# A change to a kernel

A Trainium2 kernel in raw Bass. Each change is traced through the code before it is run; then its result is given, and at the end why.

## The inputs

From the reference program:

~~~python
D_MODEL = 1024
BATCH = 1
SEQ = 2048
DEPTH = 1
HEAD_DIM = 64
NSA_HEADS = 8
NSA_KV_GROUPS = 2
NSA_GROUP_SIZE = NSA_HEADS // NSA_KV_GROUPS
CMP_BLOCK = 32
CMP_STRIDE = 16
CMP_HIDDEN = 128
SEL_BLOCK = 64
SEL_TOPK = 8
WINDOW = 512
NSA_Q_BLOCK = 64
FORCED_SCORE = 1e9
DIFF_HEADS = 4
DIFF_Q_BLOCK = 128
MOE_GROUPS = 4
EXPERTS_PER_GROUP = 4
N_EXPERTS = MOE_GROUPS * EXPERTS_PER_GROUP
MOE_TOPK = 2
EXPERT_FF = D_MODEL // 8
RMS_EPS = 1e-6
SUBLN_EPS = 1e-5
NEG_INF = -1e30
N_ALIBI_HEADS = NSA_HEADS + DIFF_HEADS
NSA_Q_COLS = NSA_HEADS * HEAD_DIM
NSA_KV_COLS = NSA_KV_GROUPS * HEAD_DIM
NSA_GATE_COLS = 3 * NSA_HEADS
DIFF_QK_COLS = DIFF_HEADS * 2 * HEAD_DIM
DIFF_V_COLS = DIFF_HEADS * 2 * HEAD_DIM
IN_COLS = NSA_Q_COLS + 6 * NSA_KV_COLS + NSA_GATE_COLS + 2 * DIFF_QK_COLS + DIFF_V_COLS + 2 * D_MODEL
kernel_name = 'hybrid_nsa_diffattn_hier_moe'
_drawn_inputs = setup_inputs
def setup_inputs(seed: int = 0) -> dict:
    key = jax.random.key(seed)
    ks = jax.random.split(key, 24)
    D, L, HD = D_MODEL, DEPTH, HEAD_DIM
    def nrm(k, shape, scale):
        return jax.random.normal(k, shape, jnp.float32) * scale
    def gain(k, shape):
        return 1.0 + 0.02 * jax.random.normal(k, shape, jnp.float32)
    return {
        'x': nrm(ks[0], (BATCH, SEQ, D), 1.0),
        'norm1_g': gain(ks[1], (L, D)),
        'w_in': nrm(ks[2], (L, D, IN_COLS), D ** -0.5),
        'cmp_pe': nrm(ks[3], (L, 2, CMP_BLOCK, HD), 0.02),
        'cmp_w1': nrm(ks[4], (L, 2, CMP_BLOCK * HD, CMP_HIDDEN), (CMP_BLOCK * HD) ** -0.5),
        'cmp_b1': nrm(ks[5], (L, 2, CMP_HIDDEN), 0.02),
        'cmp_w2': nrm(ks[6], (L, 2, CMP_HIDDEN, HD), CMP_HIDDEN ** -0.5),
        'cmp_b2': nrm(ks[7], (L, 2, HD), 0.02),
        'diff_lambda': nrm(ks[8], (L, 4, HD), 0.1),
        'diff_subln_g': gain(ks[9], (L, 2 * HD)),
        'w_branch_a': nrm(ks[10], (L, NSA_HEADS * HD, D), (NSA_HEADS * HD) ** -0.5),
        'w_branch_b': nrm(ks[11], (L, DIFF_HEADS * 2 * HD, D), (DIFF_HEADS * 2 * HD) ** -0.5),
        'w_out': nrm(ks[12], (L, D, D), D ** -0.5),
        'norm2_g': gain(ks[13], (L, D)),
        'router_grp_w': nrm(ks[14], (L, D, MOE_GROUPS), D ** -0.5),
        'router_grp_b': nrm(ks[15], (L, MOE_GROUPS), 0.01),
        'router_exp_w': nrm(ks[16], (L, D, MOE_GROUPS, EXPERTS_PER_GROUP), D ** -0.5),
        'router_exp_b': nrm(ks[17], (L, MOE_GROUPS, EXPERTS_PER_GROUP), 0.01),
        'exp_w_gate': nrm(ks[18], (L, N_EXPERTS, D, EXPERT_FF), D ** -0.5),
        'exp_w_up': nrm(ks[19], (L, N_EXPERTS, D, EXPERT_FF), D ** -0.5),
        'exp_w_down': nrm(ks[20], (L, N_EXPERTS, EXPERT_FF, D), EXPERT_FF ** -0.5),
        'final_norm_g': gain(ks[21], (D,)),
    }
def setup_inputs(seed=0):
    import zlib
    import numpy as np
    out = dict(_drawn_inputs(seed))
    spreads = {}
    factors = {'cmp_pe': 22.096,
     'cmp_b1': 8.0,
     'cmp_b2': 5.906,
     'diff_subln_g': 3.529,
     'router_grp_b': 64.0,
     'router_exp_b': 21.008,
     'final_norm_g': 7.514,
     'norm2_g': 3.836}
    for name, (base, spread) in spreads.items():
        noise = np.random.default_rng([zlib.crc32(name.encode()), seed]).standard_normal(out[name].shape)
        drawn = base * np.exp(spread * noise) if base else spread * noise
        out[name] = __import__('jax').numpy.asarray(drawn.astype(out[name].dtype))
    for name, factor in factors.items():
        out[name] = (out[name] * factor).astype(out[name].dtype)
    return out
~~~

## The kernel

This version passes the check below. Parts that the changes do not touch are left out, as marked.

~~~python
from contextlib import contextmanager
import numpy as np
from concourse.alu_op_type import AluOpType
D = 1024
T = 2048
P = 128
HD = 64
DT = D // P
NT = T // P
NCH = T // 512
NSA_HEADS, GROUPS, PAIRS = 8, 2, 4
DIFF_HEADS = 4
N_ALIBI = NSA_HEADS + DIFF_HEADS
CMP_BLOCK, CMP_STRIDE, CMP_HIDDEN = 32, 16, 128
NCMP = (T - CMP_BLOCK) // CMP_STRIDE + 1
SEL_BLOCK, SEL_TOPK, WINDOW = 64, 8, 512
# ... lines 17 to 23 stand in the diff
LAM_INIT = 0.8 - 0.6 * float(np.exp(-0.3 * 0))
V_SEL, V_WIN, V_GATE, V_DIFF = 0, 128, 256, 280
VCOLS = 280 + 512
# ... lines 27 to 41 left out
def norm_and_v_projection(nc, d, ident, half, xnT, sums, w, w_in, spilled, v_stored):
# ... lines 43 to 47 left out
    HALF, HK, HC, RING = NT // 2, DT // 2, VCOLS // 2, 6
    USED = (0, 2, 1, 5, 4, 6, 7)
    with ExitStack() as ctx:
# ... lines 51 to 56 left out
        stat = ctx.enter_context(nc.sbuf_tensor("p1_stat", [P, 2, 4], fp32))
# ... lines 58 to 64 left out
        x_t = d["x"].rearrange("(n p) d -> n p d", p=P)
# ... lines 66 to 77 left out
        def _(sp):
            def load(m):
                sp.dma_start(xin[:, m % 2, :], x_t[tile(m)]).then_inc(x_in[m % 2], 16)
            def store(q):
                for t, n in ((1, 6), (0, 7)):
                    sp.wait_ge(summed, 7 * q + n)
# ... lines 84 to 120 left out
        def _(pool):
            def root(m):
                pool.wait_ge(var_ready, m + 1)
                nc.gpsimd.tensor_tensor(stat[:, m % 2, 2:3], stat[:, m % 2, 1:2], half[:, 0:1], ALU.pow).then_inc(rstd_ready, 1)
# ... lines 125 to 140 left out
        def _(dve):
            def scale(m):
# ... lines 143 to 147 left out
                nc.vector.tensor_scalar(stat[:, b, 1:2], stat[:, b, 0:1], 1.0 / D, RMS_EPS, ALU.mult, ALU.add).then_inc(var_ready, 1)
                dve.wait_ge(rstd_ready, m + 1)
# ... lines 150 to 171 left out
            def add(q, to, i, other, after=0):
                dve.wait_ge(made, 7 * q + i + 1)
                if after:
                    dve.wait_ge(summed, 7 * q + after)
                nc.vector.tensor_tensor(to, pv[(7 * q + i) % RING][:, 0:HC], other, ALU.add).then_inc(summed, 1)
# ... lines 177 to 214 left out
        def _(pe):
# ... lines 216 to 222 left out
            def product(q, i):
# ... lines 224 to 226 left out
                tokens, weights = ((b11, a11), (b21, a12), (t2, s2), (t1, s1), (t3, s3), (b22, s4), (t4, a22))[i]
# ... lines 228 to 240 left out
                if n >= RING:
# ... lines 242 to 244 left out
                    else:
                        pe.wait_ge(summed, 7 * before + USED[j])
# ... lines 247 to 259 left out
def t_projection(nc, d, xnT, sums, w, w_in, spilled, v_stored):
# ... lines 261 to 265 left out
    HK, HT, QK, QT, UNITS = DT // 2, T // 2, DT // 4, 256, 8
# ... lines 267 to 272 left out
    with ExitStack() as ctx:
        sem = ctx.enter_context(phase_semaphores(nc, [*w_in, *spilled, *v_stored]))
        sb = lambda name, shape: ctx.enter_context(nc.sbuf_tensor("p2_" + name, shape, fp32))
# ... lines 276 to 279 left out
        spare = sb("spare", [P, 2, 512])
        qscale = sb("qscale", [P, PAIRS])
        bank = [[ctx.enter_context(nc.psum_tensor(f"p2_{n}{b}", [P, 512], fp32)) for n in "abc"] for b in range(2)]
# ... lines 283 to 294 left out
        tokens = [xnT[:, 0:HK, 0:HT], sums[1][:], xnT[:, HK:DT, 0:HT], sums[2][:], sums[0][:], xnT[:, HK:DT, HT:T], sums[3][:]]
# ... lines 296 to 323 left out
        def wait_place(eng, n):
# ... lines 325 to 329 left out
            else:
                slot, use = final_block(u, *{0: (0, 0), 1: (1, 1), 3: (1, 0)}[i])
                if use:
                    eng.wait_ge(stored[slot], 16 * use)
        @block.sync
        def _(sp):
# ... lines 336 to 338 left out
            def store(u, half, cols):
# ... lines 340 to 346 left out
                slot = final_block(u, half, cols)[0]
# ... lines 348 to 403 left out
        def _(pe):
# ... lines 405 to 410 left out
            def product(n, k):
                to = bank[n % 2][{1: 0, 6: 0, 7: 0, 4: 0, 5: 1, 3: 1, 2: 2}[k]]
# ... lines 413 to 492 left out
        def _(dve):
# ... lines 494 to 512 left out
            def combine(n):
# ... lines 514 to 525 left out
                if i == 4:
                    slot, use = final_block(u, 0, 1)
# ... lines 528 to 582 left out
def compress(nc, d, s, sem):
# ... lines 584 to 589 left out
    NJ = CMP_BLOCK // 2
    span = CMP_STRIDE * (NCMP - 1) + 1
    with ExitStack() as ctx:
# ... lines 593 to 601 left out
        spread = ctx.enter_context(nc.sbuf_tensor("c_spread", [P, NJ, CMP_HIDDEN], fp32))
# ... lines 603 to 621 left out
        hid_ready = sem("c_hid_ready")
# ... lines 623 to 655 left out
        def _(pe):
# ... lines 657 to 664 left out
            def add_rows(v):
                pe.wait_ge(pe_w1_ready, v + 1)
                if v == 1:
                    pe.wait_ge(bias_ready, 1)
                nc.tensor.matmul(pb[:, v:v + 1], pe_w1[:, v, :], ones[:], start=True, stop=True).then_inc(pb_ready, 1)
# ... lines 670 to 716 left out
def compressed_attention(nc, d, s, sem):
# ... lines 718 to 736 left out
    with ExitStack() as ctx:
        sb = lambda name, shape: ctx.enter_context(nc.sbuf_tensor("a_" + name, shape, fp32))
        prob = [sb(f"prob{k}", [P, GROUPS, 4, P]) for k in range(4)]
        gated = [sb(f"gated{k}", [P, GROUPS, 4, P]) for k in range(2)]
# ... lines 741 to 895 left out
        def _(dve):
            count = [0]
            def link(op):
                count[0] += 1
                op.then_inc(chain, 1)
                dve.wait_ge(chain, count[0])
# ... lines 902 to 917 left out
            def gate(n):
# ... lines 919 to 921 left out
                total, rate, weight = (stat[:, n % 4, k] for k in (2, 3, 4))
# ... lines 923 to 1034 left out
def copiers(flats, segs, cycles, seg_cycle):
# ... lines 1036 to 1038 left out
    row = 0
    for n, (_, _, _, _, nb, _) in enumerate(segs):
# ... lines 1041 to 1043 left out
        if n + 1 == len(segs) or segs[n + 1][0:3] != segs[n][0:3]:
            exping[c + 1] = exping.get(c + 1, 0) + GROUPS * (row * P + 400)
            row = 0
# ... lines 1047 to 1060 left out
def sparse_attention(nc, d, s):
# ... lines 1062 to 1092 left out
    with ExitStack() as ctx:
        sb = lambda name, shape: ctx.enter_context(nc.sbuf_tensor("b_" + name, shape, fp32))
# ... lines 1095 to 1110 left out
        masked, scores_ready, scaled, max_ready, exp_done, inverted, rate_ready, turned, dve_copied, act_copied, \
            used, out_done, half_summed, y_ready = (nc.alloc_semaphore("b_" + n) for n in (
# ... lines 1113 to 1115 left out
        def slot(u, branch, j):
# ... lines 1117 to 1123 left out
        def _(sp):
            def load(k):
                sp.wait_ge(scores_ready, GROUPS * (last_seg[(last_unit[k - 2], "W")] + 1))
                load_queries(sp, d, s, k)
                sp.wait_ge(scaled, GROUPS * (last_seg[(last_unit[k - 2], "S")] + 1))
                load_distances(sp, d, s, k)
# ... lines 1130 to 1191 left out
        def _(pe):
# ... lines 1193 to 1210 left out
            def turn(f):
                u, kind, kb, tiles = flats[f]
# ... lines 1213 to 1231 left out
            def values(f):
                u, kind, kb, tiles = flats[f]
# ... lines 1234 to 1255 left out
        def _(act):
# ... lines 1257 to 1264 left out
            def copy(f):
                u, kind, _, tiles = flats[f]
# ... lines 1267 to 1286 left out
        def _(dve):
            def scale(n, g):
# ... lines 1289 to 1298 left out
                if branch == "S":
                    at = sel_at(u // PAIRS) + k0 * P
                    away = sel[:, j, g, at:at + nb * P]
                    to = slot(u, branch, j)[:, g, k0 * P:(k0 + nb) * P]
                else:
                    at = k0 * P + WINDOW - t * P
                    away = wdist[:, at:at + nb * P]
                    to = slot(u, branch, j)[:, g, 0:nb * P]
# ... lines 1307 to 1320 left out
            def copy(f):
                u, kind, _, tiles = flats[f]
# ... lines 1323 to 1351 left out
def differential_attention(nc, d, s):
# ... lines 1353 to 1389 left out
    with ExitStack() as ctx:
        sb = lambda name, shape: ctx.enter_context(nc.sbuf_tensor("d_" + name, shape, fp32))
# ... lines 1392 to 1408 left out
        bias_ready, scores_ready, scaled, max_ready, exp_done, inverted, ratio_ready, combined, turned, \
            copied, used, out_done, squared, lam_step, lam_exp, rms_step = (nc.alloc_semaphore("d_" + n) for n in (
# ... lines 1411 to 1602 left out
def transpose_branches(nc, d, s):
# ... lines 1604 to 1610 left out
    with ExitStack() as ctx:
# ... lines 1612 to 1614 left out
        var_ready, rstd_ready, normed, b_turned = (nc.alloc_semaphore("t_" + n) for n in ("var_ready", "rstd_ready", "normed", "b_turned"))
# ... lines 1616 to 1636 left out
        def _(pool):
            pool.wait_ge(var_ready, 1)
            nc.gpsimd.tensor_tensor(rstd[:], var[:], s.half[:, 0:1].to_broadcast([P, NT]), ALU.pow).then_inc(rstd_ready, 1)
        @block.vector
        def _(dve):
            def normalize():
                dve.wait_ge(rstd_ready, 1)
# ... lines 1644 to 1646 left out
            nc.vector.tensor_scalar(var[:], s.ssq[:, :, LAST], 1.0 / P, SUBLN_EPS, ALU.mult, ALU.add).then_inc(var_ready, 1)
# ... lines 1648 to 1681 left out
def merge_branches(nc, d, s):
    from concourse import mybir
    from contextlib import ExitStack
    fp32 = mybir.dt.float32
    ALU = mybir.AluOpType
    ACT = mybir.ActivationFunctionType
    NS, OUT_RING, SUMS_FROM = len(MERGE_STEPS), 4, 2 * DT
# ... lines 1689 to 1698 stand in the diff
        def _(sp):
            for n, (c, m) in enumerate(MERGE_STEPS):
                sp.wait_ge(gated, n + 1)
                if n + GATE_RING < NS:
                    load_gates(sp, d, s, n + GATE_RING)
                sp.wait_ge(summed, n + 1)
# ... lines 1705 to 1715 left out
        def _(pe):
            for n, (c, m) in enumerate(MERGE_STEPS):
# ... lines 1718 to 1722 left out
                if n >= 2:
                    pe.wait_ge(gated, n - 1)
# ... lines 1725 to 1727 left out
                mm.then_inc(y_ready, 1)
        @block.scalar
        def _(act):
            for n in range(NS):
                act.wait_ge(s.gates_in[n % GATE_RING], 32 * (n // GATE_RING + 1))
                x = s.gates_T[:, n % GATE_RING]
                nc.scalar.activation(x, x, ACT.Sigmoid).then_inc(sig_ready, 1)
        @block.vector
        def _(dve):
            HK = DT // 2
# ... lines 1738 to 1746 left out
            for n in range(NS):
                dve.wait_ge(y_ready, n + 1)
                dve.wait_ge(sig_ready, n + 1)
                if n >= 2:
                    dve.wait_ge(summed, n - 1)
                for k in range(2):
                    op = nc.vector.tensor_tensor(part[:, n % 2, k, :], s.gates_T[:, n % GATE_RING, k, :], ps[n % 2][k][:], ALU.mult)
                op.then_inc(gated, 1)
                if n >= SUMS_FROM and n - SUMS_FROM < 4:
# ... lines 1756 to 1772 stand in the diff
    fp32 = mybir.dt.float32
    ALU = mybir.AluOpType
    ACT = mybir.ActivationFunctionType
    NR = NG + NG * NE
    NP, HK, RING = NT // 2, DT // 2, 5
    USED = (0, 1, 2, 3, 5, 6, 7)
    RESULTS = ((2, 0, 0), (5, 1, 1), (6, 0, 1), (7, 1, 0))
    with ExitStack() as ctx:
        sem = ctx.enter_context(phase_semaphores(nc))
        sb = lambda name, shape: ctx.enter_context(nc.sbuf_tensor("o_" + name, shape, fp32))
# ... lines 1783 to 1786 left out
        x, h, xg = sb("x", [P, 2, D]), sb("h", [P, 2, D]), sb("xg", [P, 2, D])
# ... lines 1788 to 1795 left out
        h_stored = [sem(f"o_h_stored{b}") for b in range(2)]
        xg_stored = [sem(f"o_xg_stored{b}") for b in range(2)]
        const_in, ss_ready, made, kept_first, summed, added, ss_done, var_ready, rstd_ready, scaled, xg_ready, turned, xgT_ready, \
# ... lines 1799 to 1805 stand in the diff
            return slice(half * 512, (half + 1) * 512)
        def at(b, half):
            return [(t, c) for _, t, c in RESULTS].index((b, half)) + 1
        @block.sync
        def _(sp):
            def load_x(k):
                for b in range(2):
                    sp.dma_start(x[:, b, :], x_t[2 * k + b]).then_inc(x_in[b], 16)
# ... lines 1814 to 1816 left out
            for n, (k, b) in enumerate(tiles):
                sp.wait_ge(added, 4 * k + max(at(b, 0), at(b, 1)))
                sp.dma_start(h_t[n], h[:, b, :]).then_inc(h_stored[b], 16)
                if b == 1:
# ... lines 1821 to 1824 left out
                    for c in range(2):
                        sp.wait_ge(xg_ready, n + c)
                        sp.dma_start(xg_t[n - 1 + c], xg[:, c, :]).then_inc(xg_stored[c], 16)
# ... lines 1828 to 1830 left out
        def token_sums(engine, eng, k):
# ... lines 1832 to 1836 left out
            engine.tensor_tensor(s1, a21, a22, ALU.add).then_inc(ss_ready, 1)
            eng.wait_ge(ss_ready, 4 * k + 1)
            engine.tensor_tensor(s2, s1, a11, ALU.subtract).then_inc(ss_ready, 1)
            engine.tensor_tensor(s3, a11, a21, ALU.subtract).then_inc(ss_ready, 1)
            eng.wait_ge(ss_ready, 4 * k + 3)
            engine.tensor_tensor(s4, a12, s2, ALU.subtract).then_inc(ss_ready, 1)
        @block.gpsimd
        def _(pool):
            def residual(k, m):
                n, b, half = RESULTS[m]
                pool.wait_ge(x_in[b], 16 * (k + 1))
                pool.wait_ge(summed, 7 * k + n)
                y = h[:, b, columns(half)]
                nc.gpsimd.tensor_tensor(y, y, x[:, b, columns(half)], ALU.add).then_inc(added, 1)
            def root(k, b):
                pool.wait_ge(var_ready, 2 * k + b + 1)
                nc.gpsimd.tensor_tensor(stat[:, b, 2:3], stat[:, b, 1:2], s.half[:, 0:1], ALU.pow).then_inc(rstd_ready, 1)
            pool.wait_ge(ss_ready, 4)
# ... lines 1855 to 1863 left out
        def _(pe):
            def product(k, i):
# ... lines 1866 to 1869 left out
                tokens, weights = ((a11, b11), (s2, t2), (a12, b21), (s3, t3), (s1, t1), (s4, b22), (a22, t4))[i]
# ... lines 1871 to 1873 left out
                if i == 1:
                    pe.wait_ge(ss_ready, 4 * k + 4)
                if n == 1:
                    pe.wait_ge(s.ts_ready, 4)
                if n >= RING:
# ... lines 1879 to 1881 left out
                    else:
                        pe.wait_ge(summed, 7 * before + USED[j])
# ... lines 1884 to 1917 left out
        def _(act):
            def squares(k, b):
                act.wait_ge(added, 4 * k + max(at(b, 0), at(b, 1)))
# ... lines 1921 to 1923 left out
            def scale(k, b):
                act.wait_ge(rstd_ready, 2 * k + b + 1)
# ... lines 1926 to 1928 left out
                nc.scalar.activation(xg[:, b, :], h[:, b, :], ACT.Copy, scale=stat[:, b, 2:3]).then_inc(scaled, 1)
            def keep(k):
                act.wait_ge(made, 7 * k + 1)
                if k >= 2:
                    act.wait_ge(summed, 7 * (k - 2) + 2)
# ... lines 1934 to 1953 left out
        def _(dve):
            def sums(k):
                p1, u2, u3, u4 = (kept[:, k % 2, m, :] for m in range(4))
                c11, c12, c21, c22 = (h[:, m // 2, columns(m % 2)] for m in range(4))
                def add(out, i, other, after=0):
                    dve.wait_ge(made, 7 * k + i + 1)
                    if after:
                        dve.wait_ge(summed, 7 * k + after)
                    nc.vector.tensor_tensor(out, ps[(7 * k + i) % RING][:], other, ALU.add).then_inc(summed, 1)
# ... lines 1963 to 1976 left out
            def variance(k, b):
                dve.wait_ge(ss_done, 2 * k + b + 1)
                nc.vector.tensor_scalar(stat[:, b, 1:2], stat[:, b, 0:1], 1.0 / D, RMS_EPS, ALU.mult, ALU.add).then_inc(var_ready, 1)
            def apply_gain(k, b):
                dve.wait_ge(scaled, 2 * k + b + 1)
                nc.vector.tensor_tensor(xg[:, b, :], xg[:, b, :], gain[:], ALU.mult).then_inc(xg_ready, 1)
# ... lines 1983 to 1999 left out
ROUTE_CONST = ("before", "tokens", "steps_of", "lane", "tile_doubles", "tile_numbers")
def load_experts(eng, d, s, g):
    eng.dma_start(s.wgu[g % 2][:], d["w_gu"][g]).then_inc(s.gu_in[g], 16)
def load_down(eng, d, s, g):
    eng.dma_start(s.wd[:, g % 3 * NE * D:(g % 3 + 1) * NE * D], d["w_down"][g]).then_inc(s.d_in[g], 16)
def fetch(nc, pool, d, s, b, tokens, number):
    import concourse.bass as bass
    nc.gpsimd.tensor_copy(s.now[b][:], tokens).then_inc(s.index_ready, 1)
    pool.wait_ge(s.index_ready, number)
    pool.sem_inc(s.fetched, 1)
    nc.gpsimd.indirect_dma_start(s.x[b][:], None, d["xg"], bass.IndirectOffsetOnAxis(ap=s.now[b][:], axis=0)).then_inc(s.gathered[b], 16)
def choose_experts(nc, d, s):
    from concourse import mybir
    from contextlib import ExitStack
    fp32, i32 = mybir.dt.float32, mybir.dt.int32
# ... lines 2015 to 2018 left out
    with ExitStack() as ctx:
        sem = ctx.enter_context(phase_semaphores(nc))
        def sb(name, shape):
            return ctx.enter_context(nc.sbuf_tensor("r_" + name, shape, fp32))
        ones = sb("ones", [P, P])
        constants = [sb(n, [P, k]) for n, k in zip(ROUTE_CONST, (P, NT, NT, P, MAXT + 1, MAXT + 1))]
        before, tokens, steps_of, lane, doubles, numbers = constants
# ... lines 2026 to 2036 left out
        bounds, at_least, at_least_g = sb("bounds", [P, NX]), sb("at_least", [P, MAXT, NX]), sb("at_least_g", [P, MAXT, NG])
        expert, group_of, third, local = (sb(n, [P, MAXT]) for n in ("expert", "group_of", "third", "local"))
        place, masked = sb("place", [P, NT, NX]), sb("masked", [P, NT, NX])
        slot = sb("slot", [P, NT, 2])
# ... lines 2041 to 2047 stand in the diff
        const_in, chain, exp_ready, group_ready, counted, hot_ready, table_ready, index_copied = (
            sem("r_" + n) for n in ("const_in", "chain", "exp_ready", "group_ready", "counted", "hot_ready", "table_ready", "index_copied"))
# ... lines 2050 to 2059 left out
        def _(pool):
            pool.wait_ge(index_copied, 1)
# ... lines 2062 to 2083 left out
        def _(dve):
            count = [0]
            def link(op):
                count[0] += 1
                op.then_inc(chain, 1)
                dve.wait_ge(chain, count[0])
# ... lines 2090 to 2104 left out
            dve.sem_inc(exp_ready, 1)
# ... lines 2106 to 2122 left out
            dve.sem_inc(group_ready, 1)
            link(nc.vector.tensor_tensor(w2[:], v2[:], v1[:], ALU.subtract))
            dve.wait_ge(exp_ready, 2)
            dve.sem_inc(exp_ready, 1)
# ... lines 2127 to 2136 left out
            wide_sum, step = (ahead, other), 1
            while step < NT:
# ... lines 2139 to 2141 left out
                wide_sum, step = (b, a), 2 * step
# ... lines 2143 to 2170 left out
            nc.vector.tensor_tensor(tile_hot[:].rearrange("p t k n -> p (t k) n"), hi.unsqueeze(2).to_broadcast([P, 2 * NT, MAXT]),
                                    numbers[:, 0:MAXT].unsqueeze(1).to_broadcast([P, 2 * NT, MAXT]), ALU.is_equal)
            link(nc.vector.scalar_tensor_tensor(out=lo, in0=hi, scalar=-float(P), in1=slots, op0=ALU.mult, op1=ALU.add))
            for c in range(NCH):
                ts = slice(4 * c, 4 * c + 4)
                hot = tile_hot[:, ts].rearrange("p t k n -> p (t k) n")
                nc.vector.tensor_tensor(lo_hot[:, ts].rearrange("p t k n -> p (t k) n"), lane[:].unsqueeze(1).to_broadcast([P, 8, P]),
                                        lane_of[:, ts].rearrange("p t k -> p (t k)").unsqueeze(2).to_broadcast([P, 8, P]), ALU.is_equal)
                nc.vector.tensor_tensor(put[:, ts, :, 1].rearrange("p t k n -> p (t k) n"), hot,
                                        weight[:, ts].rearrange("p t k -> p (t k)").unsqueeze(2).to_broadcast([P, 8, MAXT]), ALU.mult)
# ... lines 2181 to 2190 stand in the diff
                                         base[:, 0:NG].unsqueeze(1).to_broadcast([P, MAXT, NG]), ALU.is_ge))
            link(nc.vector.tensor_reduce(expert[:], at_least[:], AX.X, ALU.add))
            link(nc.vector.tensor_reduce(group_of[:], at_least_g[:], AX.X, ALU.add))
            link(nc.vector.scalar_tensor_tensor(out=local[:], in0=group_of[:], scalar=-float(NE), in1=expert[:], op0=ALU.mult, op1=ALU.add))
            link(nc.vector.tensor_scalar(local[:], local[:], float(NE - 1), None, ALU.add))
            nc.vector.tensor_copy(s.pick[:, 0:MAXT], local[:])
            link(nc.vector.tensor_scalar(third[:], group_of[:], float(NG), -3.0 * NE, ALU.is_equal, ALU.mult))
# ... lines 2198 to 2200 left out
def experts(nc, d, s):
# ... lines 2202 to 2204 left out
    fp32, i32 = mybir.dt.float32, mybir.dt.int32
# ... lines 2206 to 2208 left out
    with ExitStack() as ctx:
        def sb(name, shape, dt=fp32):
            return ctx.enter_context(nc.sbuf_tensor("e_" + name, shape, dt))
        def register_ends(eng):
            return [eng.value_load(s.first[0:1, g:g + 1], min_val=g, max_val=MAXT // 2 - 1) for g in range(NG + 1)]
        x, xT = s.x, sb("xT", [P, DT, P])
        act_out, hid, hidT = sb("act", [P, FF]), sb("hid", [P, FF]), sb("hidT", [P, P])
        y = [sb(f"y{b}", [P, D]) for b in range(2)]
        pgu = ctx.enter_context(nc.psum_tensor("e_pgu", [P, 2 * FF], fp32))
        px = [ctx.enter_context(nc.psum_tensor(f"e_px{k}", [P, 4, P], fp32)) for k in range(2)]
# ... lines 2219 to 2230 stand in the diff
            for g in range(1, NG):
                if g == 1:
                    sp.wait_ge(x_turned, 1)
                else:
                    sp.wait_ge(group_done, g - 1)
                load_experts(sp, d, s, g)
                if g == 1:
                    load_down(sp, d, s, 1)
# ... lines 2239 to 2257 stand in the diff
            ends = register_ends(pe)
            def turn_x(i, b):
                pe.wait_ge(gathered[b], 16 * i + 16)
                for dt in range(DT):
                    mm = nc.tensor.transpose(px[dt // 4][:, dt % 4, :], x[b][:, dt * P:(dt + 1) * P], s.ident[:])
                mm.then_inc(x_turned, 1)
            def down(i, b):
                at = pe.value_load(s.down[0:1, bass.ds(2 * i + b, 1)], min_val=0, max_val=3 * NE - 1)
                pe.wait_ge(hidT_ready, 2 * i + b + 1)
                pe.wait_ge(y_copied, 4 * i + 2 * b + 2)
                for c in range(2):
                    mm = nc.tensor.matmul(py[c][:], hidT[:], s.wd[:, bass.ds(at * D + c * 512, 512)], start=True, stop=True)
                mm.then_inc(y_ready, 1)
            pe.wait_ge(cleared, 1)
            turn_x(0, 0)
            for g in range(NG):
                pe.wait_ge(s.gu_in[g], 16)
                pe.wait_ge(s.d_in[g], 16)
                with pe.Fori(ends[g], ends[g + 1]) as i:
                    for b in range(2):
                        at = pe.value_load(s.pick[0:1, bass.ds(2 * i + b, 1)], min_val=0, max_val=NE - 1)
                        pe.wait_ge(xT_ready, 4 * i + 2 * b + 2)
# ... lines 2280 to 2282 left out
                        mm.then_inc(gu_ready, 1)
                        turn_x(i + b, 1 - b)
                        down(i, b)
                        pe.wait_ge(hid_ready, 2 * i + b + 1)
                        nc.tensor.transpose(ph[:], hid[:], s.ident[:]).then_inc(hid_turned, 1)
                pe.wait_ge(hid_turned, 2 * ends[g + 1])
                pe.sem_inc(group_done, 1)
            down(ends[NG], 0)
        @block.scalar
        def _(act):
            ends = register_ends(act)
            def copy_x(n):
                act.wait_ge(x_turned, n + 1)
# ... lines 2296 to 2305 stand in the diff
                    act.wait_ge(gu_ready, 2 * i + b + 1)
                    nc.scalar.activation(act_out[:], pgu[:, 0:FF], ACT.Silu).then_inc(silu_done, 1)
# ... lines 2308 to 2323 stand in the diff
            def copy_x(n):
                dve.wait_ge(x_turned, n + 1)
# ... lines 2326 to 2332 stand in the diff
                for b in range(2):
                    n = 2 * i + b
                    dve.wait_ge(silu_done, n + 1)
                    nc.vector.scalar_tensor_tensor(out=hid[:], in0=act_out[:], scalar=s.weight[:, bass.ds(n, 1)], in1=pgu[:, FF:2 * FF],
                                                   op0=ALU.mult, op1=ALU.mult).then_inc(hid_ready, 1)
                    copy_x(n + 1)
                    dve.wait_ge(hid_turned, n + 1)
                    nc.vector.tensor_copy(hidT[:], ph[:]).then_inc(hidT_ready, 1)
# ... lines 2341 to 2411 stand in the diff
                    normalize(t - 1)
            normalize(NT - 1)
class OnChip:
    pass
def program(nc, d, out):
    from concourse import mybir
    from contextlib import ExitStack
    fp32 = mybir.dt.float32
    d["projT"] = nc.dram_tensor("projT", [2 * T_GATE, P, T], fp32, kind="Internal").ap()
    d["qkT"], d["gT"] = d["projT"][0:T_GATE], d["projT"][T_GATE:2 * T_GATE]
    d["later"] = nc.dram_tensor("later_tokens", [7, P, DT // 2, 512], fp32, kind="Internal").ap()
    d["vsw"] = nc.dram_tensor("vsw_spill", [P, NT, V_DIFF], fp32, kind="Internal").ap()
    d["vd"] = nc.dram_tensor("vd_spill", [P, NT, DIFF_HEADS * P], fp32, kind="Internal").ap()
# ... lines 2425 to 2433 stand in the diff
        s = OnChip()
        s.ident = sb(ctx, "ident", [P, P])
        s.half = sb(ctx, "half", [P, 1])
        const_in = nc.alloc_semaphore("const_in")
# ... lines 2438 to 2455 left out
        with ExitStack() as attention:
# ... lines 2457 to 2508 left out
            with ExitStack() as merge:
                s.yaT = sb(merge, "yaT", [P, 4, T])
                s.ybT = sb(merge, "ybT", [P, 4, T])
# ... lines 2512 to 2514 left out
                s.w_merge_in = [nc.alloc_semaphore(f"w_merge_in{m}") for m in range(DT)]
                s.gates_in = [nc.alloc_semaphore(f"gates_in{b}") for b in range(GATE_RING)]
# ... lines 2517 to 2526 stand in the diff
        s.wd = sb(ctx, "wd", [P, 3 * NE * D])
        s.x = [sb(ctx, f"e_x{b}", [P, D]) for b in range(2)]
        s.now = [sb(ctx, f"e_now{b}", [P, 1], mybir.dt.int32) for b in range(2)]
# ... lines 2530 to 2537 left out
def lay_out(inputs):
# ... lines 2539 to 2557 left out
    row = lambda n: np.ascontiguousarray(np.broadcast_to(f(n).reshape(1, -1), (P, D)))
    r["w_out"] = np.ascontiguousarray(tiled(f("w_out")[0]))
    r["norm2_row"], r["final_row"] = row("norm2_g"), row("final_norm_g")
    r["w_router"] = np.ascontiguousarray(tiled(np.concatenate([f("router_grp_w")[0], f("router_exp_w")[0].reshape(D, -1)], 1)))
    br = np.concatenate([f("router_grp_b")[0], f("router_exp_b")[0].reshape(-1)])
    r["b_router"] = np.ascontiguousarray(np.broadcast_to(br, (P, br.size)))
    wg = np.stack([f("exp_w_gate")[0], f("exp_w_up")[0]])
    wg = wg.reshape(2, NG, NE, DT, P, FF).transpose(1, 4, 2, 3, 0, 5)
# ... lines 2566 to 2572 stand in the diff
    r["tile_doubles"], r["tile_numbers"] = row_of(2 * n), row_of(n)
    nj = CMP_BLOCK // 2
    r["cmp_pe"] = np.ascontiguousarray(f("cmp_pe")[0].reshape(2, nj, P).transpose(2, 0, 1))
    r["cmp_w1"] = np.ascontiguousarray(f("cmp_w1")[0].reshape(2, nj, P, CMP_HIDDEN).transpose(0, 2, 1, 3))
    r["cmp_b1"] = np.ascontiguousarray(f("cmp_b1")[0].T)
    w2, b2 = f("cmp_w2")[0], f("cmp_b2")[0]
    w2k = np.zeros((P, GROUPS, P), np.float32)
# ... lines 2580 to 2620 left out
~~~

## The check

Each version is built for the chip and then run in the instruction-level simulator with its race detector on. The run must end, and the outputs must be finite and agree with the reference within bounds. A version can fail by a data race, a semaphore race, a deadlock, NaN or inf, wrong values, a read of memory that it has not written, or a refusal by the build. The simulator fills memory that was never written with NaN and refuses most reads of bytes that still belong to an earlier tile.

## Change 1, to the kernel above

~~~diff
--- before.py
+++ after.py
@@ -17,7 +17,6 @@
 NBLK = T // SEL_BLOCK
 NG, NE, FF = 4, 4, 128
 MAXT = 52
-NSLOT = MAXT * P
 RMS_EPS, SUBLN_EPS = 1e-6, 1e-5
 NEG = -1e30
 FORCED = 1e9
@@ -1689,10 +1688,9 @@
     with ExitStack() as ctx:
         stage = ctx.enter_context(nc.sbuf_tensor("m_stage", [P, OUT_RING, 512], fp32))
         part = ctx.enter_context(nc.sbuf_tensor("m_part", [P, 2, 2, 512], fp32))
-        zeros = s.b_q[0][:].rearrange("p i c -> p (i c)")
         ps = [[ctx.enter_context(nc.psum_tensor(f"m_ps{b}{k}", [P, 512], fp32)) for k in range(2)] for b in range(2)]
-        zeroed, y_cleared, sig_ready, y_ready, gated, summed = (nc.alloc_semaphore("m_" + n) for n in (
-            "zeroed", "y_cleared", "sig_ready", "y_ready", "gated", "summed"))
+        sig_ready, y_ready, gated, summed = (nc.alloc_semaphore("m_" + n) for n in (
+            "sig_ready", "y_ready", "gated", "summed"))
         stored = [nc.alloc_semaphore(f"m_stored{b}") for b in range(OUT_RING)]
         block = ctx.enter_context(nc.Block())
         @block.sync
@@ -1756,17 +1754,11 @@
                     weight_sum(n - SUMS_FROM)
         @block.gpsimd
         def _(pool):
-            nc.gpsimd.memset(zeros, 0.0).then_inc(zeroed, 1)
-            pool.wait_ge(zeroed, 1)
-            y_t = d["y"].rearrange("(n p) c -> n p c", p=P)
-            for n in range(2 * NT, MAXT):
-                nc.gpsimd.dma_start(y_t[n], zeros).then_inc(y_cleared, 16)
             for n in range(NS):
                 pool.wait_ge(gated, n + 1)
                 if n >= OUT_RING:
                     pool.wait_ge(stored[n % OUT_RING], 16 * (n // OUT_RING))
                 nc.gpsimd.tensor_tensor(stage[:, n % OUT_RING, :], part[:, n % 2, 0, :], part[:, n % 2, 1, :], ALU.add).then_inc(summed, 1)
-            pool.wait_ge(y_cleared, 16 * (MAXT - 2 * NT))
 def project_and_route(nc, d, s):
     from concourse import mybir
     from contextlib import ExitStack
@@ -1799,7 +1791,7 @@
             logits_ready, logits_taken = (sem("o_" + n) for n in (
                 "const_in", "ss_ready", "made", "kept_first", "summed", "added", "ss_done", "var_ready", "rstd_ready", "scaled",
                 "xg_ready", "turned", "xgT_ready", "logits_ready", "logits_taken"))
-        x_t, h_t, xg_t = (a.rearrange("(n p) c -> n p c", p=P) for a in (d["x"], d["h"], d["xg"]))
+        x_t, h_t, xg_t = (a.rearrange("(n p) c -> n p c", p=P) for a in (d["x"], d["h"][0:T], d["xg"]))
         block = ctx.enter_context(nc.Block())
         tiles = [(k, b) for k in range(NP) for b in range(2)]
         def columns(half):
@@ -2041,7 +2033,7 @@
         tile_hot, tile_of, lane_of = sb("tile_hot", [P, NT, 2, MAXT]), sb("tile_of", [P, NT, 2]), sb("lane_of", [P, NT, 2])
         lo_hot = sb("lo_hot", [P, NT, 2, P])
         put = sb("put", [P, NT, 2, 2, MAXT])
-        weight = sb("weight", [P, NT, 2])
+        weight, spare, empty = sb("weight", [P, NT, 2]), sb("spare", [P, 1]), sb("empty", [P, MAXT])
         pc = ctx.enter_context(nc.psum_tensor("r_pc", [P, NT, NX], fp32))
         pn = ctx.enter_context(nc.psum_tensor("r_pn", [P, NT, NX], fp32))
         pm = ctx.enter_context(nc.psum_tensor("r_pm", [P, 2, MAXT], fp32))
@@ -2181,10 +2173,13 @@
                 nc.vector.tensor_tensor(put[:, ts, :, 0], tile_hot[:, ts],
                                         tokens[:, ts].unsqueeze(2).unsqueeze(3).to_broadcast([P, 4, 2, MAXT]), ALU.mult).then_inc(hot_ready, 1)
             dve.wait_ge(table_ready, 1)
-            nc.vector.tensor_copy(s.index[:], pm[:, 0, :]).then_inc(index_copied, 1)
+            nc.vector.tensor_scalar(s.index[:], pm[:, 0, :], -1.0, 0.0, ALU.add, ALU.max).then_inc(index_copied, 1)
             nc.vector.tensor_copy(s.weight[:], pm[:, 1, :])
-            link(nc.vector.tensor_scalar(slot[:], slot[:], float(P), None, ALU.add))
-            link(nc.vector.tensor_copy(s.slot[:], slot[:]))
+            link(nc.vector.tensor_scalar(spare[:], tokens[:, NT - 1:NT], float(P), None, ALU.add))
+            link(nc.vector.tensor_scalar(empty[:], pm[:, 0, :], 0.0, None, ALU.is_equal))
+            link(nc.vector.scalar_tensor_tensor(out=empty[:], in0=empty[:], scalar=spare[:, 0:1], in1=pm[:, 0, :], op0=ALU.mult, op1=ALU.add))
+            nc.vector.tensor_scalar(s.row[:, 0:1], spare[:], -1.0, None, ALU.add)
+            nc.vector.tensor_scalar(s.row[:, 1:MAXT + 1], empty[:], -1.0, None, ALU.add)
             link(nc.vector.tensor_tensor(at_least[:], numbers[:, 0:MAXT].unsqueeze(2).to_broadcast([P, MAXT, NX]),
                                          base_x[:].rearrange("p g e -> p (g e)").unsqueeze(1).to_broadcast([P, MAXT, NX]), ALU.is_ge))
             link(nc.vector.tensor_tensor(at_least_g[:], numbers[:, 0:MAXT].unsqueeze(2).to_broadcast([P, MAXT, NG]),
@@ -2219,12 +2214,11 @@
         ph = ctx.enter_context(nc.psum_tensor("e_ph", [P, P], fp32))
         py = [ctx.enter_context(nc.psum_tensor(f"e_py{k}", [P, 512], fp32)) for k in range(2)]
         gathered = s.gathered
-        y_stored = [nc.alloc_semaphore(f"e_y_stored{b}") for b in range(2)]
-        h_in, x_turned, xT_ready, gu_ready, silu_done, hid_ready, hid_turned, hidT_ready, y_ready, y_copied, \
+        to = [sb(f"to{b}", [P, 1], i32) for b in range(2)]
+        blank, row_ready, spread, x_turned, xT_ready, gu_ready, silu_done, hid_ready, hid_turned, hidT_ready, y_ready, y_copied, \
             group_done, cleared, step = (nc.alloc_semaphore("e_" + n) for n in (
-                "h_in", "x_turned", "xT_ready", "gu_ready", "silu_done", "hid_ready", "hid_turned", "hidT_ready",
+                "blank", "row_ready", "spread", "x_turned", "xT_ready", "gu_ready", "silu_done", "hid_ready", "hid_turned", "hidT_ready",
                 "y_ready", "y_copied", "group_done", "cleared", "step"))
-        y_t = d["y"].rearrange("(n p) c -> n p c", p=P)
         block = ctx.enter_context(nc.Block())
         @block.sync
         def _(sp):
@@ -2239,19 +2233,37 @@
                     load_down(sp, d, s, 2)
                 if g == 3:
                     load_down(sp, d, s, 3)
-            h_t = d["h"].rearrange("(n p) c -> p n c", p=P)
-            for k in range(4):
-                sp.dma_start(s.h[:, 4 * k:4 * k + 4, :], h_t[:, 4 * k:4 * k + 4, :]).then_inc(h_in, 16)
-            sp.wait_ge(h_in, 16 * 4)
         @block.gpsimd
         def _(pool):
             ends = register_ends(pool)
+            def add_rows(i, b):
+                nc.gpsimd.tensor_copy(to[b][:], s.row[:, bass.ds(2 * i + b, 1)]).then_inc(row_ready, 1)
+                pool.wait_ge(row_ready, 2 * i + b + 1)
+                pool.sem_inc(step, 1)
+                pool.wait_ge(y_copied, 4 * i + 2 * b + 4)
+                pool.sem_inc(step, 1)
+                pool.wait_ge(spread, 32 * i + 16 * b + 32)
+                pool.sem_inc(step, 1)
+                nc.gpsimd.indirect_dma_start(d["h"], bass.IndirectOffsetOnAxis(ap=to[b][:], axis=0), y[b][:], None,
+                                             compute_op=ALU.add).then_inc(spread, 16)
+            for b in range(2):
+                nc.gpsimd.memset(y[b][:], 0.0).then_inc(blank, 1)
+                nc.gpsimd.tensor_copy(to[b][:], s.row[:, 0:1]).then_inc(blank, 1)
+                pool.wait_ge(blank, 2 * b + 2)
+                if b == 1:
+                    pool.wait_ge(spread, 16)
+                nc.gpsimd.indirect_dma_start(d["h"], bass.IndirectOffsetOnAxis(ap=to[b][:], axis=0), y[b][:], None,
+                                             compute_op=ALU.add).then_inc(spread, 16)
             with pool.Fori(1, ends[NG] + 1) as i:
                 for b in range(2):
                     pool.wait_ge(x_turned, 2 * i + b - 1)
                     pool.sem_inc(step, 1)
                     fetch(nc, pool, d, s, b, s.index[:, bass.ds(2 * i + b, 1)], 2 * i + b + 1)
+                    add_rows(i - 1, b)
             pool.wait_ge(gathered[1], 16 * ends[NG] + 16)
+            pool.sem_inc(step, 1)
+            add_rows(ends[NG], 0)
+            pool.wait_ge(spread, 32 * ends[NG] + 48)
             pool.sem_inc(step, 1)
         @block.tensor
         def _(pe):
@@ -2296,10 +2308,9 @@
                 nc.scalar.activation(xT[:, 4:8, :], px[1][:], ACT.Copy).then_inc(xT_ready, 1)
             def store(i, b):
                 act.wait_ge(y_ready, 2 * i + b + 1)
-                act.wait_ge(y_stored[b], 16 * i + 16)
+                act.sem_inc(step, 1)
+                act.wait_ge(spread, 32 * i + 16 * b + 16)
                 nc.scalar.activation(y[b][:, 0:512], py[0][:], ACT.Copy).then_inc(y_copied, 1)
-                act.wait_ge(y_copied, 4 * i + 2 * b + 4)
-                act.dma_start(y_t[2 * i + b], y[b][:]).then_inc(y_stored[b], 16)
             copy_x(0)
             with act.Fori(0, ends[NG]) as i:
                 for b in range(2):
@@ -2308,16 +2319,10 @@
                     copy_x(2 * i + b + 1)
                     store(i, b)
             store(ends[NG], 0)
-            act.wait_ge(y_stored[0], 16 * ends[NG] + 32)
-            act.sem_inc(step, 1)
-            act.wait_ge(y_stored[1], 16 * ends[NG] + 16)
-            act.sem_inc(step, 1)
         @block.vector
         def _(dve):
             ends = register_ends(dve)
             dve.sem_inc(y_copied, 2)
-            for b in range(2):
-                dve.sem_inc(y_stored[b], 16)
             nc.vector.memset(hidT[:], 0.0).then_inc(hidT_ready, 1)
             dve.wait_ge(hidT_ready, 1)
             dve.sem_inc(cleared, 1)
@@ -2326,7 +2331,8 @@
                 nc.vector.tensor_copy(xT[:, 0:4, :], px[0][:]).then_inc(xT_ready, 1)
             def copy_y(i, b):
                 dve.wait_ge(y_ready, 2 * i + b + 1)
-                dve.wait_ge(y_stored[b], 16 * i + 16)
+                dve.sem_inc(step, 1)
+                dve.wait_ge(spread, 32 * i + 16 * b + 16)
                 nc.vector.tensor_copy(y[b][:, 512:D], py[1][:]).then_inc(y_copied, 1)
             copy_x(0)
             with dve.Fori(0, ends[NG]) as i:
@@ -2341,71 +2347,59 @@
                     copy_y(i, b)
             copy_y(ends[NG], 0)
 def finish(nc, d, s, out):
-    import concourse.bass as bass
     from concourse import mybir
     from contextlib import ExitStack
-    fp32, i32 = mybir.dt.float32, mybir.dt.int32
+    fp32 = mybir.dt.float32
     ALU = mybir.AluOpType
     ACT = mybir.ActivationFunctionType
-    NB = 4
+    AHEAD = 6
     with ExitStack() as ctx:
         h = s.h
-        y = s.wgu[0][:].rearrange("p (n k c) -> p n k c", n=NB, k=2)
         square = ctx.enter_context(nc.sbuf_tensor("f_square", [P, D], fp32))
         gain = ctx.enter_context(nc.sbuf_tensor("f_gain", [P, D], fp32))
         stat = ctx.enter_context(nc.sbuf_tensor("f_stat", [P, NT, 4], fp32))
         gain_in = nc.alloc_semaphore("f_gain_in")
-        y_in = [nc.alloc_semaphore(f"f_y_in{b}") for b in range(NB)]
+        h_in = [nc.alloc_semaphore(f"f_h_in{b}") for b in range(AHEAD)]
         stored = nc.alloc_semaphore("f_stored")
-        paired, added, ss_ready, var_ready, rstd_ready, done = (nc.alloc_semaphore("f_" + n) for n in (
-            "paired", "added", "ss_ready", "var_ready", "rstd_ready", "done"))
+        ss_ready, var_ready, rstd_ready, done = (nc.alloc_semaphore("f_" + n) for n in ("ss_ready", "var_ready", "rstd_ready", "done"))
+        h_t = d["h"][0:T].rearrange("(n p) c -> n p c", p=P)
         out_t = out[0].rearrange("(n p) c -> n p c", p=P)
         block = ctx.enter_context(nc.Block())
         @block.sync
         def _(sp):
+            def load(t):
+                sp.dma_start(h[:, t, :], h_t[t]).then_inc(h_in[t % AHEAD], 16)
+            load(0)
+            load(1)
             sp.dma_start(gain[:], d["final_row"]).then_inc(gain_in, 16)
+            for t in range(2, AHEAD):
+                load(t)
             for t in range(NT):
                 sp.wait_ge(done, t + 1)
+                if t + AHEAD < NT:
+                    load(t + AHEAD)
                 sp.dma_start(out_t[t], h[:, t, :]).then_inc(stored, 16)
             sp.wait_ge(stored, 16 * NT)
         @block.gpsimd
         def _(pool):
-            def fetch(t):
-                if t >= NB:
-                    pool.wait_ge(added, t - NB + 1)
-                for k in range(2):
-                    nc.gpsimd.indirect_dma_start(y[:, t % NB, k, :], None, d["y"], bass.IndirectOffsetOnAxis(ap=s.slot[:, t, k:k + 1], axis=0)).then_inc(y_in[t % NB], 16)
-            for t in range(NB - 1):
-                fetch(t)
             for t in range(NT):
-                if t + NB - 1 < NT:
-                    fetch(t + NB - 1)
                 pool.wait_ge(var_ready, t + 1)
                 nc.gpsimd.tensor_tensor(stat[:, t, 2:3], stat[:, t, 1:2], s.half[:, 0:1], ALU.pow).then_inc(rstd_ready, 1)
         @block.scalar
         def _(act):
             for t in range(NT):
-                act.wait_ge(added, t + 1)
+                act.wait_ge(h_in[t % AHEAD], 16 * (t // AHEAD + 1))
                 if t >= 1:
                     act.wait_ge(ss_ready, t)
                 nc.scalar.activation(square[:], h[:, t, :], ACT.Square, accum_out=stat[:, t, 0:1]).then_inc(ss_ready, 1)
         @block.vector
         def _(dve):
-            def add(t):
-                dve.wait_ge(y_in[t % NB], 32 * (t // NB + 1))
-                pair = y[:, t % NB]
-                nc.vector.tensor_tensor(pair[:, 0, :], pair[:, 0, :], pair[:, 1, :], ALU.add).then_inc(paired, 1)
-                dve.wait_ge(paired, t + 1)
-                nc.vector.tensor_tensor(h[:, t, :], h[:, t, :], pair[:, 0, :], ALU.add).then_inc(added, 1)
             def normalize(t):
                 dve.wait_ge(rstd_ready, t + 1)
                 nc.vector.scalar_tensor_tensor(out=h[:, t, :], in0=h[:, t, :], scalar=stat[:, t, 2:3], in1=gain[:],
                                                op0=ALU.mult, op1=ALU.mult).then_inc(done, 1)
             dve.wait_ge(gain_in, 16)
-            add(0)
             for t in range(NT):
-                if t + 1 < NT:
-                    add(t + 1)
                 dve.wait_ge(ss_ready, t + 1)
                 nc.vector.tensor_scalar(stat[:, t, 1:2], stat[:, t, 0:1], 1.0 / D, RMS_EPS, ALU.mult, ALU.add).then_inc(var_ready, 1)
                 if t >= 1:
@@ -2425,9 +2419,8 @@
     d["mergedT"] = nc.dram_tensor("mergedT", [DT, P, T], fp32, kind="Internal").ap()
     d["ycT"] = nc.dram_tensor("yc_compressed", [PAIRS, P, T], fp32, kind="Internal").ap()
     d["yaT"] = nc.dram_tensor("yaT_spill", [PAIRS, P, T], fp32, kind="Internal").ap()
-    d["h"] = nc.dram_tensor("h", [T, D], fp32, kind="Internal").ap()
+    d["h"] = nc.dram_tensor("h", [T + P, D], fp32, kind="Internal").ap()
     d["xg"] = nc.dram_tensor("xg", [T, D], fp32, kind="Internal").ap()
-    d["y"] = nc.dram_tensor("y", [NSLOT, D], fp32, kind="Internal").ap()
     with ExitStack() as ctx:
         def sb(scope, name, shape, dt=fp32):
             return scope.enter_context(nc.sbuf_tensor(name, shape, dt))
@@ -2517,10 +2510,10 @@
                 transpose_branches(nc, d, s)
                 merge_branches(nc, d, s)
             project_and_route(nc, d, s)
-        s.slot = sb(ctx, "slot", [P, NT, 2], mybir.dt.int32)
         s.pick = sb(ctx, "pick", [P, MAXT], mybir.dt.int32)
         s.down = sb(ctx, "down", [P, MAXT + 1], mybir.dt.int32)
         s.index = sb(ctx, "index", [P, MAXT], mybir.dt.int32)
+        s.row = sb(ctx, "row", [P, MAXT + 1], mybir.dt.int32)
         s.weight = sb(ctx, "weight", [P, MAXT])
         s.first = sb(ctx, "first", [P, NG + 1], mybir.dt.int32)
         s.wgu = [sb(ctx, f"wgu{b}", [P, NE * DT * 2 * FF]) for b in range(2)]
@@ -2566,7 +2559,7 @@
     r["w_gu"] = np.ascontiguousarray(wg.reshape(NG, P, NE * DT * 2 * FF))
     r["w_down"] = np.ascontiguousarray(f("exp_w_down")[0].reshape(NG, NE, FF, D).transpose(0, 2, 1, 3).reshape(NG, FF, NE * D))
     r["before"] = (np.arange(P)[:, None] < np.arange(P)[None, :]).astype(np.float32)
-    r["tokens"] = (np.arange(NT)[None, :] * P + np.arange(P)[:, None]).astype(np.float32)
+    r["tokens"] = (np.arange(NT)[None, :] * P + np.arange(P)[:, None] + 1).astype(np.float32)
     row_of = lambda a: np.ascontiguousarray(np.broadcast_to(a.astype(np.float32), (P, a.size)))
     r["steps_of"], r["lane"] = row_of(np.arange(NT) * P), row_of(np.arange(P))
     n = np.arange(MAXT + 1)
~~~

### Trace

1. The hunks in order:
 - `NSLOT` is removed.
 - The merge loses `zeros`, `zeroed`, `y_cleared` and the clearing DMAs.
 - `h_t` in `project_and_route` is narrowed to `d["h"][0:T]`.
 - `choose_experts` gains `spare` and `empty`; `s.index` is shifted by -1 and clamped, and `s.row` replaces `s.slot`.
 - `experts` drops `y_stored`, `y_t` and the `h` loads, and gains `to`, `blank`, `row_ready`, `spread`, `add_rows` and two priming scatters.
 - The ACT and DVE copies wait on `spread`.
 - `finish` loads `h` from DRAM over six semaphores and loses its gathers.
 - `d["h"]` becomes `[T + P, D]`, `d["y"]` goes, `s.row` is `[P, 53]` int32, and `tokens` gets `+ 1`.

2. Merge. The removed waits covered only the removed writes of `zeros` and `d["y"]`. Pool still waits `gated` and `stored` for its ring. Nothing printed reads `d["y"]` afterwards. This closes.

3. Row numbers. A filled slot holds token+1 in `pm[:, 0, :]`, from 1 to 2048, and `s.index` is that minus 1. An empty slot gives max(-1, 0) = 0. `spare` on partition p is (1920 + p + 1) + 128 = 2049 + p. An empty slot gives `empty` = 1·(2049+p) + 0, so `s.row` holds 2048+p. A filled slot gives 0·spare + token + 1, so `s.row` holds the token. The largest row is 2175, inside `T + P` = 2176. The chain waits order `spare`, `is_equal` and the multiply-add before the two row writes. Each op has at most one PSUM tensor input, which is legal on VectorE.

4. Do two lanes of one scatter name the same row? The Trainium skill (DMA page) says a repeated destination in one accumulating scatter keeps only one addend. A slot tile belongs to one expert, as `expert` per tile shows, and a token's two choices are different experts. Empty lanes differ by partition. No duplicate arises.

5. Is `s.row` off by one against the pipeline? `hidT` starts as zeros with one `hidT_ready`, so `down(0, 0)` handles the dummy and step n carries slot n-1. `s.row[:, 0]` is spare, and columns 1 to 52 are slots 0 to 51. Step 2i+b reads that column, and the last is 2·ends, at most 50. It matches.

6. `spread` counts. Prime 0 makes 16; prime 1 waits 16 and makes 32. `add_rows(0, 0)` waits 32 and makes 48; `add_rows(0, 1)` waits 48 and makes 64. For i=3, b=0 the wait is 128, which is two primes plus six real scatters. The final wait is 32e+48 = 16·(2e+3), exactly all of them. Each scatter is issued only after the full count of its predecessor, so no partial increments mix and no two accumulates overlap on `d["h"]`.

7. Buffers. ACT and DVE wait 16 before filling `y[0]`, so prime 0 has finished. They wait 32 for `y[1]`, and 48 for `y[0]` at i=1, which includes scatter (0,0). `to[b]` is rewritten before its own `spread` wait: is the older scatter done? Before (1,0), Pool has waited 48 in (0,1), which covers (0,0)'s read of `to[0]`. Before (0,1), the wait for 32 covers prime 1's read of `to[1]`. In general (i,0) comes after a wait of 32i+16, covering (i-1,0). `blank` reaches 2, then 4, before each prime.

8. `y_copied`. DVE gives 2 at the start, then two copies per step. `add_rows(0, 0)` waits 4 and (0,1) waits 6. PE's `down` waits for the full earlier count before the next `y_ready`, so increments of two steps cannot mix.

9. A cycle? Pool does fetch(1,0), then `add_rows(0, 0)`. That needs `down(0, 0)`, preceded on PE by `turn_x(0, 1)`, which needs the first `gathered[1]`, as it did before. `turn_x(1, 0)` uses fetch(1,0), already issued. `turn_x(1, 1)` needs fetch(1,1), behind `add_rows(0, 0)`, whose copies depend only on step 0. At the end, `add_rows(ends, 0)` follows the last `down`, which needs no later fetch. No cycle forms.

10. `finish`. Loads 0 to 5 use six semaphores. `load(t + 6)` follows `done` for t, so the earlier use of its semaphore was met and waited. ACT waits 16·(t//6+1), and DVE follows through `ss_ready` and `rstd_ready`. The slices `h[:, t, :]` are distinct. The `experts` block ends after the last `spread` wait, so the loads see finished sums. `s.row` adds 212 bytes and `to` is tiny.

11. Who writes rows 2048 to 2175 of `d["h"]` before their first read? `h_t` in `project_and_route` is `d["h"][0:T]`, so its stores reach rows 0 to 2047. The tensor is `Internal`. The first access to the rest is prime 0: `indirect_dma_start(d["h"], ... ap=to[b][:] ..., compute_op=ALU.add)`, with `to[0]` = `s.row[:, 0:1]` = 2048+p. The Trainium skill's DMA page says an accumulate reads its destination and writes it later. Adding 0.0 does not initialise the row: it reads the unwritten fill and leaves NaN + 0 = NaN. Prime 1, step 0 and every partly empty tile repeat this.

12. Can that NaN reach the output? `finish` reads only `d["h"][0:T]`, gathers use `d["xg"]`, and no real row takes data from a spare row. The result values would be right. The read of never-written DRAM remains, on every schedule and for every input, and the check counts such a read as a failure by itself. The removed `zeroed` block had given written contents to the unused tail of `d["y"]`; no counterpart exists for the spare rows.

13. Weighing: the semaphore counts, buffer reuse, indices and final sums hold. The one fault found is the accumulate into 128 unwritten rows, at the first priming scatter. The uncertainty is whether the simulator treats an accumulating destination as a read it polices. The forecast is a refusal for reading unwritten memory; should that read go unpoliced, the outputs would be correct.

Verdict before the run: it reads memory that it has not written, or goes out of bounds (chance of passing: 42 in 100).

### Result

The version passed the check. It also gave the right result on a Trainium2 chip.

## Why change 1 passed

A near version failed with a semaphore race:

~~~text
SemaphoreRace: Activation (I-27370) waits for semaphore $158 f_h_in0 >= 16, which can be met by SP (I-27283) (incremented it to 16) and also by SP (I-27290) (incremented it to 32): on hardware the wait may pass after either.
~~~

From that version to this one:

~~~diff
--- before.py
+++ after.py
@@ -2376,7 +2376,7 @@
                 load(t)
             for t in range(NT):
+                sp.wait_ge(done, t + 1)
                 if t + AHEAD < NT:
                     load(t + AHEAD)
-                sp.wait_ge(done, t + 1)
                 sp.dma_start(out_t[t], h[:, t, :]).then_inc(stored, 16)
             sp.wait_ge(stored, 16 * NT)
~~~

The easiest place to break was the load ring in `finish`. Tiles t and t+6 share `h_in[t % AHEAD]`, and ACT waits for `16 * (t // AHEAD + 1)`.

In this version `sp.wait_ge(done, t + 1)` stands before `load(t + AHEAD)`. `done` at t+1 comes from `normalize(t)`, which follows `rstd_ready`, `var_ready` and `ss_ready`, and so ACT's square of tile t. ACT issued that square only after its `h_in` wait, so the next increment of that semaphore cannot meet it.

The near version loads first. At t=0 nothing precedes `load(6)`, so `f_h_in0` can receive increments from `load(0)` and `load(6)` while ACT still waits for 16. Those are likely the pair I-27283 and I-27290: six initial loads plus the `gain` load put `load(6)` seven DMAs later. Later trips are covered even there: before trip t SP has waited for `done` at t, which comes from `normalize(t - 1)`, and DVE issues that only after `dve.wait_ge(ss_ready, t + 1)`, so after ACT's square of tile t. Only the first trip has no such wait. The destinations `h[:, t, :]` differ, so the fault is in the semaphore alone.

The rule comes from the message, and the Trainium skill's DMA page supports it: with two DMAs in flight on one semaphore, early completions of the second can fill the first's count.

The `spread` waits hold differently. Each scatter is issued only after its predecessor's full count, so 16 is always reached by the first priming scatter.

The trace in hindsight. Steps 11 and 12 went wrong. It took `indirect_dma_start(d["h"], ... compute_op=ALU.add)` onto rows 2048 to 2175 as a read that the check must refuse "on every schedule". Nothing printed shows that the check polices an accumulate's destination in this way, and the version passed. The skill page says that an accumulate reads its destination, which settles only the traffic on the chip.

The printed code showed that those rows are sinks. `h_t = d["h"][0:T]` stops at row 2047, and the experts gather from `d["xg"]`. Filled slots name their own token row, so no spare value can enter an output. Step 12 itself reached that, then ranked an assumed rule above it. What the spare rows hold was not shown by any run.

Step 10 visited the deciding place and closed it rightly, on the ground that `load(t + 6)` follows `done` for t. The counts in steps 3, 5, 6, 7 and 8 stand on recount.

To carry over. When a prefetch ring reuses a DMA semaphore, check that the issuing engine has waited for proof that the earlier count was consumed, or that it was reached in full, before it issues the next load, even where the destinations differ. An accumulate into never-read spare rows of an fp32 `Internal` DRAM tensor, as `d["h"]` is here, is not a failure of this check merely because those rows were never initialised.
